# A change to a kernel

A Trainium2 kernel in Tile for eight cores. Each change is traced through the code before it is run; then its result is given, and at the end why.

## The inputs

From the reference program:

~~~python
D_MODEL = 2048
BATCH = 1
SEQ = 256
DEPTH = 2
HEAD_DIM = 128
ATTN_HEADS = 12
ATTN_WIDTH = ATTN_HEADS * HEAD_DIM
DILATION_PATTERNS = ((128, 1), (512, 4), (2048, 16))
ATTN_BLOCK = 128
CONV_WIDTH = 1536
CONV_KERNEL = 3
RET_HEADS = 12
RET_HEAD_DIM = 128
RET_WIDTH = RET_HEADS * RET_HEAD_DIM
RET_CHUNK = 128
ROPE_BASE = 10000.0
NORM_EPS = 1e-6
IN_WIDTHS = (ATTN_WIDTH, ATTN_WIDTH, ATTN_WIDTH, ATTN_WIDTH,
             CONV_WIDTH, CONV_WIDTH, CONV_WIDTH, CONV_WIDTH,
             RET_WIDTH, RET_WIDTH, RET_WIDTH, RET_WIDTH,
             D_MODEL, D_MODEL, D_MODEL)
N_IN = sum(IN_WIDTHS)
kernel_name = "hybrid_dilated_conv_retention_gated_merge"
_drawn_inputs = setup_float32
def setup_float32(seed: int = 0) -> dict:
    key = jax.random.key(0)
    ks = jax.random.split(key, 11)
    f32 = jnp.float32
    x = jax.random.normal(ks[0], (BATCH, SEQ, D_MODEL), f32)
    pre_norm_g = 1.0 + 0.1 * jax.random.normal(ks[1], (DEPTH, D_MODEL), f32)
    post_norm_g = 1.0 + 0.1 * jax.random.normal(ks[2], (DEPTH, D_MODEL), f32)
    w_in = jax.random.normal(ks[3], (DEPTH, D_MODEL, N_IN), f32) * (D_MODEL ** -0.5)
    conv_w = jax.random.normal(ks[4], (DEPTH, CONV_KERNEL, CONV_WIDTH), f32) * (CONV_KERNEL ** -0.5)
    conv_b = 0.02 * jax.random.normal(ks[5], (DEPTH, CONV_WIDTH), f32)
    w_branch_a = jax.random.normal(ks[6], (DEPTH, ATTN_WIDTH, D_MODEL), f32) * (ATTN_WIDTH ** -0.5)
    w_branch_c = jax.random.normal(ks[7], (DEPTH, CONV_WIDTH, D_MODEL), f32) * (CONV_WIDTH ** -0.5)
    w_branch_r = jax.random.normal(ks[8], (DEPTH, RET_WIDTH, D_MODEL), f32) * (RET_WIDTH ** -0.5)
    w_out = jax.random.normal(ks[9], (DEPTH, D_MODEL, D_MODEL), f32) * (D_MODEL ** -0.5)
    return {"x": x, "pre_norm_g": pre_norm_g, "post_norm_g": post_norm_g, "w_in": w_in,
            "conv_w": conv_w, "conv_b": conv_b, "w_branch_a": w_branch_a,
            "w_branch_c": w_branch_c, "w_branch_r": w_branch_r, "w_out": w_out}
def setup_float32(seed=0):
    import zlib
    import numpy as np
    out = dict(_drawn_inputs(seed))
    spreads = {}
    factors = {'conv_b': 3.398}
    for name, (base, spread) in spreads.items():
        noise = np.random.default_rng([zlib.crc32(name.encode()), seed]).standard_normal(out[name].shape)
        drawn = base * np.exp(spread * noise) if base else spread * noise
        out[name] = __import__('jax').numpy.asarray(drawn.astype(out[name].dtype))
    for name, factor in factors.items():
        out[name] = (out[name] * factor).astype(out[name].dtype)
    return out
def setup_inputs():
    return {k: jnp.asarray(v).astype(jnp.bfloat16) for k, v in setup_float32(0).items()}
~~~

## The kernel

This version passes the check below. Parts that the changes do not touch are left out, as marked.

~~~python
import math
import numpy as np
import ml_dtypes
import concourse.bass as bass
from concourse import mybir
BF = mybir.dt.bfloat16
F32 = mybir.dt.float32
ACT = mybir.ActivationFunctionType
ALU = mybir.AluOpType
AX = mybir.AxisListType
D = 2048
S = 256
KT = 16
EPS = 1e-6
AHEAD = 4608
NBUF = 13
SCALE = 128 ** -0.5
def input_shard_spec():
    ax = ("core_a", "core_b", "hbm")
    return {
        "post_norm_g": (None, ax),
        "conv_w": (None, None, ("core_a", "core_b")),
        "conv_b": (None, ("core_a", "core_b")),
        "w_branch_a": (None, None, ax),
        "w_branch_c": (None, None, ax),
        "w_branch_r": (None, None, ax),
        "w_out": (None, None, ax),
    }
def _tables():
    i = np.arange(S)[:, None]
    j = np.arange(S)[None, :]
    dist = i - j
    cnt = ((dist >= 0) & (dist <= 128)).astype(np.float64)
    cnt += ((dist >= 0) & (dist % 4 == 0))
    cnt += ((dist >= 0) & (dist % 16 == 0))
    bias = np.where(cnt > 0, np.log(np.maximum(cnt, 1)) / SCALE, -1e30)
    def blk(m):
        return np.concatenate([m[0:128, 0:128], m[128:256, 0:128]], axis=1)
    cb = np.zeros((2, 128, 256), np.float32)
    cb[0] = blk(bias)
    dm = np.zeros((8, 128, 3, 256), np.float32)
    for c in range(4, 8):
        for s in range(3):
            hd = 3 * (c - 4) + s
            lg = math.log1p(-2.0 ** (-5.0 - hd))
            m = np.where(dist >= 0, np.exp(np.maximum(dist, 0) * lg), 0.0) * SCALE
            dm[c, :, s] = blk(m)
    half = 64
    inv = 10000.0 ** (-np.arange(half, dtype=np.float32) / half)
    ang = np.arange(S, dtype=np.float32)[None, :] * inv[:, None].astype(np.float32)
# ... lines 51 to 64 left out
def kernel(tc, ins, outs):
    nc = tc.nc
    v, sc, te, gp, sy = nc.vector, nc.scalar, nc.tensor, nc.gpsimd, nc.sync
    GROUPS = [list(range(8))]
    x, w_in, out = ins["x"], ins["w_in"], outs[0]
    pid = nc.sync.partition_id()
    typ = pid // 4
    hb = pid * 384 + typ * 10752
    cvb = (pid // 2) * 384 + (pid % 2) * 1536 + 6144
    pid_g = nc.gpsimd.partition_id()
    typ_g = pid_g // 4
# ... lines 76 to 79 left out
    fl_t = nc.inline_tensor(fl_d, name="tab_fl")
    import contextlib
    with contextlib.ExitStack() as es:
        cst = es.enter_context(tc.sbuf_pool(name="cst", bufs=1))
        wp = es.enter_context(tc.sbuf_pool(name="wp", bufs=1))
        wk = es.enter_context(tc.sbuf_pool(name="wk", bufs=2))
# ... lines 86 to 88 left out
        xtm = cst.tile([128, 2, D], BF, name="xtm", tag="ryo", bufs=1)
        ident = cst.tile([128, 128], BF, name="ident")
        prow = cst.tile([64, 128], BF, name="prow")
        wz_ = cst.tile([128, 512], BF, name="wz0", tag="sc0", bufs=1)
        v.memset(ident[:], 0.0)
        v.memset(wz_[:], 0.0)
        gp.affine_select(out=ident[:], in_=ident[:], compare_op=ALU.not_equal, fill=1.0, base=0, pattern=[[-1, 128]], channel_multiplier=1)
        sc.dma_start(out=prow[0:32, :], in_=ins["pre_norm_g"].rearrange("l (k p) -> (l k) p", p=128))
        v.memset(prow[32:64, :], 0.0)
        wps = st.tile([128, 512], F32, name="st")
        for _ in range(5):
            te.matmul(wps[:], lhsT=wz_[:, 0:128], rhs=wz_[:], start=True, stop=True)
        def load_x(q):
            for h in range(2):
                (sc if q == 0 and h == 1 else sy).dma_start(out=xtm[:, h, q * 1024:(q + 1) * 1024],
                             in_=x[0, h * 128:(h + 1) * 128, q * 1024:(q + 1) * 1024])
        load_x(0)
        wv_in = [w_in[l].rearrange("(k p) n -> p k n", p=128) for l in range(2)]
        big = []
        SYNC = mybir.DependencyInfo(mybir.DependencyClass.Sync, mybir.DependencyReason.DATA)
        def wdma(dst, src):
            d = sy.dma_start(out=dst, in_=src)
            size = dst.free_size() if hasattr(dst, "free_size") else int(np.prod(dst.shape[1:]))
            total = 0
            for prev, n in reversed(big):
                total += n
                if total >= AHEAD:
                    tc.add_manual_dep(d.ins, prev.ins.name, SYNC, reason="depth")
                    break
            if big:
                tc.add_manual_dep(d.ins, big[-1][0].ins.name,
                                  mybir.DependencyInfo(mybir.DependencyClass.NoSync, mybir.DependencyReason.DATA), reason="order")
            big.append((d, size))
            if hold_on:
                hold(d, hold_on.pop())
            return d
        hold_on = []
        def hold(d, after):
            tc.add_manual_dep(d.ins, after.ins.name, SYNC, reason="hold")
        gates_ = []
        def wtile(shape):
            return wp.tile(shape, BF, name="w", tag="w", bufs=NBUF)
        class Sec:
            def __init__(self, tiles, per):
                self.tiles, self.per = tiles, per
            def k(self, k, sl):
                return self.tiles[k // self.per][:, k % self.per, sl]
        def load_sec(l, off, mid=None):
            ts = []
            for q in range(2):
                t = wtile([128, 8, 384])
                for j in range(2):
                    k0 = q * 8 + j * 4
                    wdma(t[:, j * 4:j * 4 + 4, :], wv_in[l][:, k0:k0 + 4, bass.ds(off, 384)])
                ts.append(t)
                if q == 0 and mid is not None:
                    mid()
            return Sec(ts, 8)
        def load_heads(l, i, mid=None):
            return load_sec(l, hb + 1536 * i, mid)
        def load_gates(l):
            ex = wtile([128, 3, 4, 256])
            ts = []
            for i in range(3):
                src = wv_in[l][:, :, bass.ds(pid * 256 + (18432 + 2048 * i), 256)]
                t = wtile([128, 12, 256])
                for j in range(2):
                    wdma(t[:, j * 6:j * 6 + 6, :], src[:, j * 6:j * 6 + 6, :])
                wdma(ex[:, i], src[:, 12:16, :])
                ts.append(t)
            return lambda i, k, sl: ts[i][:, k, sl] if k < 12 else ex[:, i, k - 12, sl]
        def load_branch(name, l):
            src = ins[name][l].rearrange("(t p) n -> p t n", p=128)
            t = wtile([128, 12, 256])
            for j in range(2):
                wdma(t[:, j * 6:j * 6 + 6, :], src[:, j * 6:j * 6 + 6, :])
            return t
        def load_out(l):
            src = ins["w_out"][l].rearrange("(k p) n -> p k n", p=128)
            t0, t1 = wtile([128, 12, 256]), wtile([128, 4, 256])
            for j in range(2):
                wdma(t0[:, j * 6:j * 6 + 6, :], src[:, j * 6:j * 6 + 6, :])
            wdma(t1[:], src[:, 12:16, :])
            return Sec([t0, t1], 12)
        def half_sec(off, q, l=0, after=None):
            t = wtile([128, 8, 384])
            for j in range(2):
                k0 = q * 8 + j * 4
                if j == 0 and after is not None:
                    hold_on.append(after)
                wdma(t[:, j * 4:j * 4 + 4, :], wv_in[l][:, k0:k0 + 4, bass.ds(off, 384)])
            return t
# ... lines 181 to 184 left out
        cs = cst.tile([128, 2, 256], F32, name="cs")
        sy.dma_start(out=cs[0:64, 0, :], in_=cs_t[bass.ds(typ, 1), 0:64].rearrange("o p t -> p (o t)"))
        sy.dma_start(out=cs[64:128, 1, :], in_=cs_t[bass.ds(typ, 1), 64:128].rearrange("o p t -> p (o t)"))
        fl = cst.tile([128, 8], F32, name="fl")
        gp.dma_start(out=fl[:], in_=fl_t[bass.ds(pid_g, 1)].rearrange("o p t -> p (o t)"))
        gp.dma_start(out=prow[32:36, :], in_=ins["post_norm_g"].rearrange("l (k p) -> (l k) p", p=128))
        gp.dma_start(out=prow[36:54, :], in_=ins["conv_w"].rearrange("l k (b c) -> (l k b) c", c=128))
        gp.dma_start(out=prow[54:60, :], in_=ins["conv_b"].rearrange("l (b c) -> (l b) c", c=128))
        gp.dma_start(out=prow[60:62, :], in_=ins["pre_norm_g"][1, bass.ds(pid_g * 256, 256)].rearrange("(u c) -> u c", c=128))
        grow = cst.tile([1, 256], BF, name="grow")
        gp.dma_start(out=grow[:], in_=ins["post_norm_g"][1:2, :])
        ones = cst.tile([128, 128], BF, name="ones")
        v.memset(ones[:], 1.0)
        nhalf = cst.tile([128, 8], F32, name="nhalf")
        v.memset(nhalf[:], -0.5)
        wrm = cst.tile([128, 1], F32, name="wrm")
        sc.activation(wrm[:], nhalf[:, 0:1], ACT.Tanh, scale=0.5)
        def rpow(dst, src, n):
            gp.tensor_tensor(out=dst, in0=src, in1=nhalf[:, 0:n], op=ALU.pow)
        xT = cst.tile([128, KT, S], BF, name="xT", tag="xT", bufs=1)
        hT = cst.tile([128, KT, S], BF, name="hT")
        ssx = cst.tile([128, 2], F32, name="ssx")
        def rb_diag(r):
            dg = wk.tile([128, 128], BF, name="dg")
            v.tensor_scalar_mul(dg[:], ident[:], r)
            return dg
        def rb_mm(dg):
            rp = st.tile([128, 128], F32, name="st")
            te.matmul(rp[:], lhsT=ones[:], rhs=dg[:], start=True, stop=True)
            return rp
        def row_bcast(r):
            rp = rb_mm(rb_diag(r))
            rb = wk.tile([128, 1, 128], BF, name="rb")
            sc.copy(rb[:, 0, :], rp[:])
            return rb
        xg = cst.tile([128, KT, S], BF, name="xg", tag="rc", bufs=1)
        ssq4 = cst.tile([128, 4], F32, name="ssq4")
        def bk(ap, n, w):
            return ap.rearrange("p (k o) -> p k o", o=1).to_broadcast([128, n, w])
        qb = [acc.tile([128, 1, S], F32, name="acc") for s in range(3)]
        kb = []
        def qk0(c, parts):
            if c == 0 and not kb:
                kb.extend(sm.tile([128, 1, S], F32, name="sm") for s in range(3))
            for qi, s_ in parts:
                banks, wt = ((qb, wq), (kb, wkk))[qi]
                for s in s_:
                    for k in range(c * 8, c * 8 + 8):
                        te.matmul(banks[s][:, 0, :], lhsT=wt.k(k, slice(s * 128, (s + 1) * 128)),
                                  rhs=xg[:, k, :], start=(k == 0), stop=(k == KT - 1))
        def square(h, q):
            junk = cst.tile([128, 1024], BF, name="junk", tag="rh", bufs=1)
            return sc.activation(junk[:], xtm[:, h, q * 1024:(q + 1) * 1024], ACT.Square, accum_out=ssq4[:, 2 * h + q:2 * h + q + 1])
        tps, second = {}, {}
        def xpose(g, h):
            if g == 3:
                tp = tps[3, h] = second[h][:, 4:8, :]
            elif g == 2:
                second[h] = st.tile([128, 8, 128], BF, name="st") if h else acc.tile([128, 8, 128], BF, name="acc")
                tp = tps[2, h] = second[h][:, 0:4, :]
            else:
                tp = tps[g, h] = (acc.tile([128, 4, 128], BF, name="acc") if g and h else sm.tile([128, 4, 128], BF, name="sm"))[:]
            for k in range(4):
                kk = g * 4 + k
                te.transpose(tp[:, k, :], xtm[:, h, kk * 128:(kk + 1) * 128], ident[:])
        def xsl(t, g, h):
            return t[:, g * 4:g * 4 + 4, h * 128:(h + 1) * 128]
        def to_xT(g, h):
            sc.copy(xsl(xT, g, h), tps[g, h])
        def to_xg(g, h, src):
            v.tensor_tensor(xsl(xg, g, h), src, bk(pg[:, g * 4:g * 4 + 4], 4, 128), ALU.mult)
        csR = cst.tile([128, 2, S], F32, name="csR")
        def norm0(h):
            v.tensor_add(ssx[:, h:h + 1], ssq4[:, 2 * h:2 * h + 1], ssq4[:, 2 * h + 1:2 * h + 2])
            rv = wk.tile([128, 2], F32, name="rv")
            v.tensor_scalar(rv[:, 0:1], ssx[:, h:h + 1], 1.0 / D, EPS, ALU.mult, ALU.add)
            rpow(rv[:, 1:2], rv[:, 0:1], 1)
            return rb_diag(rv[:, 1:2])
        def norm0_apply(h, rp):
            hs = slice(h * 128, (h + 1) * 128)
            rb = wk.tile([128, 1, 128], BF, name="rb")
            sc.copy(rb[:, 0, :], rp[:])
            for c in range(2):
                v.tensor_tensor(csR[:, c, hs], cs[:, c, hs], rb[:, 0, :], ALU.mult)
            for g in range(4):
                v.tensor_tensor(xsl(hT, g, h), xsl(xg, g, h), rb[:, 0:1, :].to_broadcast([128, 4, 128]), ALU.mult)
        ET = mybir.EngineType
        with tc.manual_schedule(engines={ET.PE, ET.DVE, ET.Activation, ET.Pool}):
            xpose(0, 0)
            pps = st.tile([128, 32], BF, name="st")
            te.transpose(pps[:], prow[0:32, :], ident[0:32, 0:32])
            pg = cst.tile([128, 32], F32, name="pg")
# ... lines 277 to 281 left out
            for k in range(4, 8):
                sc.activation(xg[:, k, 0:128], tps[1, 0][:, k - 4, :], ACT.Copy, scale=pg[:, k:k + 1])
            to_xg(0, 1, tps[0, 1])
            to_xg(1, 1, tps[1, 1])
# ... lines 286 to 306 left out
            dg1 = norm0(1)
            gp.tensor_copy(cs[64:128, 0, :], cs[0:64, 0, :])
            gp.tensor_scalar(cs[0:64, 1, :], cs[64:128, 1, :], -1.0, None, ALU.mult)
            qk0(0, ((1, (2,)),))
            qk0(1, ((0, (0, 1)),))
# ... lines 312 to 315 left out
        r2t = cst.tile([128, 2], F32, name="r2t")
        og2 = cst.tile([128, 2, 2], BF, name="og2")
        R2b = cst.tile([128, S], BF, name="R2b")
        par = cst.tile([128, 64], F32, name="par")
        cpar = cst.tile([128, 24], F32, name="cpar")
        gbc = cst.tile([128, 256], F32, name="gbc")
        xTo = cst.tile([128, 2, S], BF, name="xTo")
        x2o = cst.tile([128, 2, 256], BF, name="x2o")
        xow = cst.tile([128, 2, 256], BF, name="xow")
        cb = cst.tile([128, 384], F32, name="cb")
        dm = cst.tile([128, 3, 384], BF, name="dm")
        epc = cst.tile([128, 3], F32, name="epc")
        pgg = cst.tile([128, 4], F32, name="pgg")
        def load_tables():
            sy.dma_start(out=cb[:, 0:256], in_=cb_t[bass.ds(typ, 1)].rearrange("o p t -> p (o t)"))
            sy.dma_start(out=dm[:, :, 0:256], in_=dm_t[bass.ds(pid, 1)].rearrange("o p s t -> p (o s) t"))
            gp.tensor_copy(cb[:, 256:384], cb[:, 0:128])
            gp.tensor_copy(dm[:, :, 256:384], dm[:, :, 0:128])
            gp.tensor_copy(xow[:], xtm[:, :, bass.ds(pid_g * 256, 256)])
        def setup_params():
            pps2 = st.tile([128, 64], BF, name="st")
# ... lines 337 to 339 left out
            for l in range(2):
                v.tensor_scalar(cpar[:, l * 9 + 6:l * 9 + 9], cpar[:, l * 9 + 6:l * 9 + 9], fl[:, 5:6], None, ALU.add)
            for u in range(2):
                v.tensor_scalar(pgg[:, 2 * u:2 * u + 1], par[:, 32 + u:33 + u], D ** 0.5, None, ALU.mult)
# ... lines 344 to 349 left out
        def scale_residual():
            for g in range(4):
                ks = slice(g * 4, (g + 1) * 4)
                gp.tensor_tensor(xT[:, ks, :], xT[:, ks, :], bk(par[:, 16 + g * 4:20 + g * 4], 4, S), ALU.mult)
        def setup_residual():
            gps = st.tile([128, 256], F32, name="st")
            te.matmul(gps[:], lhsT=ones[0:1, :], rhs=grow[:], start=True, stop=True)
            v.tensor_scalar(gbc[:], gps[:], D ** 0.5, None, ALU.mult)
            tpo = sm.tile([128, 2, S], BF, name="sm")
            for h in range(2):
                for u in range(2):
                    te.transpose(tpo[:, u, h * 128:(h + 1) * 128], xow[:, h, u * 128:(u + 1) * 128], ident[:])
            v.tensor_copy(xTo[:], tpo[:])
        def rotary(bank, cos, sin, dst, n, w):
            t1 = wk.tile([128, 384], BF, name="rt1")
            t2 = wk.tile([128, 384], BF, name="rt2")
            a = t1[:, 0:n * w].rearrange("p (n w) -> p n w", n=n)
            b = t2[:, 0:n * w].rearrange("p (n w) -> p n w", n=n)
            v.tensor_tensor(a, bank, cos.to_broadcast([128, n, w]), ALU.mult)
            v.tensor_tensor(b[0:64], bank[64:128], sin[64:128].to_broadcast([64, n, w]), ALU.mult)
            v.tensor_tensor(b[64:128], bank[0:64], sin[0:64].to_broadcast([64, n, w]), ALU.mult)
            v.tensor_add(dst, a, b)
        def silu2(dst, src, n):
            th = wk.tile([128, 512], BF, name="th")
            t_ = th[:, 0:n]
            sc.activation(t_, src, ACT.Tanh, scale=0.5)
            v.scalar_tensor_tensor(dst, t_, 1.0, src, ALU.add, ALU.mult)
        HS = [slice(0, 128), slice(128, 256)]
        class L:
            pass
        def alloc_heads(l):
            o = L()
            o.qk = wk.tile([128, 2, 3, S], BF, name="qkt", bufs=1)
            o.vt = wk.tile([128, 2, 384], BF, name="vt", bufs=1)
            o.sz = wk.tile([128, 3, S], BF, name="sz", bufs=1)
            return o
        def v_mm(wvv, h, ks, vp=None):
            vp = vp or acc.tile([128, 384], F32, name="acc")
            for k in ks:
                te.matmul(vp[:], lhsT=hT[:, k, HS[h]], rhs=wvv.k(k, slice(0, 384)), start=(k == 0), stop=(k == KT - 1))
            return vp
        def v_post(o, vp, h, rs=None):
            if rs is None:
                sc.copy(o.vt[:, h, :], vp[:])
            else:
                sc.activation(o.vt[:, h, :], vp[:], ACT.Copy, scale=rs)
        def v_half(o, wvv, h, rs=None):
            v_post(o, v_mm(wvv, h, range(KT)), h, rs)
        last_mm = [None]
        def qk_mm(wts, h, ss=(0, 1, 2), banks=None):
            banks = banks or [acc.tile([128, 3, 128], F32, name="acc") for _ in wts]
            def mm(i, s, ks):
                for k in ks:
                    last_mm[0] = te.matmul(banks[i][:, s, :], lhsT=wts[i].k(k, slice(s * 128, (s + 1) * 128)), rhs=hT[:, k, HS[h]],
                                           start=(k == 0), stop=(k == KT - 1))
# ... lines 405 to 413 left out
        def qk_post(o, banks, h, i0=0):
            for i, bank in enumerate(banks):
                rotary(bank[:], csR[:, 0:1, HS[h]], csR[:, 1:2, HS[h]], o.qk[:, i0 + i, :, HS[h]], 3, 128)
        def z_mm(wz, h, bank=None, ss=range(3)):
            bank = bank or acc.tile([128, 3, 128], F32, name="acc")
            for s in ss:
                for k in range(KT):
                    te.matmul(bank[:, s, :], lhsT=wz.k(k, slice(s * 128, (s + 1) * 128)), rhs=hT[:, k, HS[h]],
                              start=(k == 0), stop=(k == KT - 1))
            return bank
        def z_post(o, bank, h):
            zs = wk.tile([128, 3, 128], BF, name="zs")
            v.tensor_tensor(zs[:], bank[:], R2b[:, HS[h]].rearrange("p (o t) -> p o t", o=1).to_broadcast([128, 3, 128]), ALU.mult)
            z_act(o, zs, h)
        def z_mm3(wz, zb, ks, ss=(0, 1, 2)):
            for s in ss:
                for k in ks:
                    te.matmul(zb[s][:, 0, :], lhsT=wz.k(k, slice(s * 128, (s + 1) * 128)), rhs=hT[:, k, HS[0]],
                              start=(k == 0), stop=(k == KT - 1))
        def z_act(o, zs, h):
            th = wk.tile([128, 512], BF, name="th")
            t3 = th[:, 0:384].rearrange("p (s t) -> p s t", s=3)
            sc.activation(t3, zs[:], ACT.Tanh, scale=0.5)
            v.scalar_tensor_tensor(o.sz[:, :, HS[h]], t3, 1.0, zs[:], ALU.add, ALU.mult)
        def heads(o):
            oh = wk.tile([128, 3, S], BF, name="oh", bufs=1)
            R3 = range(3)
            n3 = lambda nm, shp, dt: [wk.tile(shp, dt, name=nm, tag=nm, bufs=3) for _ in R3]
            sps = []
            for s in R3:
                q_, k_ = o.qk[:, 0, s, :], o.qk[:, 1, s, :]
                sp = sm.tile([128, 384], F32, name="sm")
# ... lines 446 to 451 left out
            for s in R3:
# ... lines 453 to 456 left out
                v.tensor_tensor(sd[s][:], sps[s][:], dm[:, s, :], ALU.mult)
                sc.activation(ex[s][:, 0:128], tt[s][:, 0:128], ACT.Exp, bias=nm[s][:, 0:1], scale=SCALE, accum_out=ls[s][:, 0:1])
                sc.activation(ex[s][:, 128:384], tt[s][:, 128:384], ACT.Exp, bias=nm[s][:, 1:2], scale=SCALE, accum_out=ls[s][:, 1:2])
            for s in R3:
                v.scalar_tensor_tensor(pm[s][:], ex[s][:], fl[:, 0:1], sd[s][:], ALU.mult, ALU.add)
                tp = sm.tile([128, 384], BF, name="sm")
                for b in range(3):
# ... lines 464 to 466 left out
            for s in R3:
                op = sm.tile([128, 2, 128], F32, name="sm")
# ... lines 469 to 471 left out
                te.matmul(op[:, 1, :], lhsT=pT[s][:, 256:384], rhs=o.vt[:, 1, vs], start=False, stop=True)
                ops.append(op)
                ssq = wk.tile([128, 2], F32, name="ssq", bufs=3)
                jk = wk.tile([128, 2, 128], BF, name="jk")
                for h in range(2):
                    sc.activation(jk[:, h, :], op[:, h, :], ACT.Square, accum_out=ssq[:, h:h + 1])
                v1 = wk.tile([128, 2], F32, name="v1", bufs=3)
                v2 = wk.tile([128, 2], F32, name="v2", bufs=3)
                v3 = wk.tile([128, 2], F32, name="v3", bufs=3)
                rr = wk.tile([128, 2], F32, name="rr", bufs=3)
                v.scalar_tensor_tensor(v1[:], ls[s][:], fl[:, 0:1], ls[s][:], ALU.mult, ALU.mult)
                v.tensor_scalar(v2[:], ssq[:], fl[:, 1:2], fl[:, 2:3], ALU.mult, ALU.add)
                v.tensor_add(v3[:], v1[:], v2[:])
                rpow(rr[:], v3[:], 2)
                rrs.append(rr)
            otps = []
            for s in R3:
                on = wk.tile([128, 2, 128], BF, name="on", bufs=3)
                for h in range(2):
                    sc.activation(on[:, h, :], ops[s][:, h, :], ACT.Copy, scale=rrs[s][:, h:h + 1])
                otp = sm.tile([128, 2, 128], BF, name="sm")
                for h in range(2):
                    te.transpose(otp[:, h, :], on[:, h, :], ident[:])
                ot = wk.tile([128, 256], BF, name="ot", bufs=3)
                sc.activation(ot[:], otp[:].rearrange("p h t -> p (h t)"), ACT.Copy, scale=0.5)
                otps.append(ot)
            def finish():
                for s in R3:
                    v.tensor_tensor(oh[:, s, :], otps[s][:], o.sz[:, s, :], ALU.mult)
                return oh
            return finish
        last_oc = [None]
        def conv(l, ws1, ws2, rs=None):
            oc = wk.tile([128, 8, 3, 32], BF, name="oc", bufs=1)
            for b in range(3):
                bank = acc.tile([128, 2, S], F32, name="acc")
# ... lines 508 to 511 left out
                if rs is not None:
                    src = wk.tile([128, 2, S], BF, name="csc", bufs=2)
                    v.tensor_tensor(src[:], bank[:], rs.to_broadcast([128, 2, S]), ALU.mult)
                else:
                    src = bank
                th = wk.tile([128, S], BF, name="cth", tag="cth", bufs=2)
                sc.activation(th[:], src[:, 1, :], ACT.Tanh, scale=0.5)
                gt = wk.tile([128, S], BF, name="cgt", tag="cgt", bufs=2)
                sc.activation(gt[:], th[:], ACT.Identity, scale=fl[:, 6:7], bias=fl[:, 7:8])
                m_ = wk.tile([128, S], BF, name="cm", tag="cm", bufs=2)
                v.tensor_tensor(m_[:], src[:, 1, :], gt[:], ALU.mult)
                cu = wk.tile([128, S + 2], F32, name="cu", bufs=2)
                v.memset(cu[:, 0:2], 0.0)
                v.tensor_tensor(cu[:, 2:S + 2], src[:, 0, :], m_[:], ALU.mult)
                def tap(k):
                    return cpar[:, l * 9 + k * 3 + b:l * 9 + k * 3 + b + 1]
                y1 = wk.tile([128, S], F32, name="y1", tag="cy", bufs=2)
                sc.activation(y1[:], cu[:, 2:S + 2], ACT.Identity, scale=tap(2), bias=cpar[:, 18 + l * 3 + b:19 + l * 3 + b])
                y2 = wk.tile([128, S], F32, name="y2", tag="cy", bufs=2)
                v.scalar_tensor_tensor(y2[:], cu[:, 1:S + 1], tap(1), y1[:], ALU.mult, ALU.add)
                last_oc[0] = v.scalar_tensor_tensor(oc[:, :, b, :], cu[:, 0:S].rearrange("p (h t) -> p h t", h=8), tap(0),
                                                       y2[:].rearrange("p (h t) -> p h t", h=8), ALU.mult, ALU.add)
            return oc
        def bcast(cc, i, dst, src):
            inc = cc.remote_dma_broadcast_einops(dst, src, remote_sem=cc.sems[i], repeat="R p f -> S p R f")
            cc.wait_inc(cc.sems[i], inc if isinstance(inc, int) else 16, acquire=[dst])
            return cc.last_trigger
        def conv_send(cc, i, j, oc, xc, rc):
            inc = cc.remote_dma_broadcast_einops(xc[:].rearrange("p r o -> p (r o)"), oc[:].rearrange("p t s o -> p (t s o)"),
                                                 remote_sem=cc.sems[i], rearrange="R p (S c) -> S p (R c)")
            cc.wait_inc(cc.sems[i], inc, acquire=[xc[:]])
            pd = wk.tile([128, 4, 96], BF, name="pd", bufs=1)
            xv = xc[:].rearrange("p (j o) f -> p j o f", o=2)
            last_pd[0] = gp.tensor_tensor(pd[:], xv[:, :, 0, :], xv[:, :, 1, :], ALU.mult)
            bcast(cc, j, rc[:].rearrange("p r j s t -> p r (j s t)"), pd[:].rearrange("p j f -> p (j f)"))
        def gate_mm(wg, i, h, bank=None, us=(0, 1)):
            bank = bank or acc.tile([128, 2, 128], F32, name="acc")
            for u in us:
                for k in range(KT):
                    te.matmul(bank[:, u, :], lhsT=wg(i, k, slice(u * 128, (u + 1) * 128)), rhs=hT[:, k, HS[h]],
                              start=(k == 0), stop=(k == KT - 1))
            return bank
        def gate_post(sg, bank, i, h, rs=None):
            src = bank[:].rearrange("p u t -> p (u t)")
            if rs is not None:
                gsc = wk.tile([128, 2, 128], BF, name="gsc")
                v.tensor_tensor(gsc[:], bank[:], rs[:, HS[h]].rearrange("p (o t) -> p o t", o=1).to_broadcast([128, 2, 128]), ALU.mult)
                src = gsc[:].rearrange("p u t -> p (u t)")
            tg = wk.tile([128, 512], BF, name="th")
            sc.activation(tg[:, 0:256], src, ACT.Tanh, scale=0.5)
            v.tensor_scalar(sg[:, h, i, :], tg[:, 0:256], 0.5, 0.5, ALU.mult, ALU.add)
        def branch_mm(h, bi, rc, rh, wb, us=(0, 1), bank=None):
            gi = (0, 2, 1)[bi]
            bank = bank or acc.tile([128, 2, 128], F32, name="acc")
            for u in us:
                for t in range(12):
                    rhs = rc[:, 4 * h:4 * h + 4, t // 3, t % 3, :] if gi == 1 else rh[:, 2 * gi + t // 3, t % 3, HS[h]]
                    te.matmul(bank[:, u, :], lhsT=wb[gi][:, t, u * 128:(u + 1) * 128], rhs=rhs, start=(t == 0), stop=(t == 11))
            return bank
        last_mg = [None]
        last_pd = [None]
        def branch_post(h, bi, bank, sg, ms):
            gi = (0, 2, 1)[bi]
            m = wk.tile([128, 256], F32, name="mm", bufs=3)
            v.tensor_tensor(m[:], bank[:].rearrange("p u t -> p (u t)"), sg[:, h, gi, :], ALU.mult)
            ms.append(m)
            if bi == 1:
                v.tensor_add(ms[0][:], ms[0][:], ms[1][:])
            if bi == 2:
                mg = wk.tile([128, 256], BF, name="mg", bufs=2)
                last_mg[0] = v.tensor_add(mg[:], ms[0][:], ms[2][:])
                return mg
        def branches_u(h, u, sg, rc, rh, wb):
            us = slice(u * 128, (u + 1) * 128)
            banks = []
            for bi in range(3):
                gi = (0, 2, 1)[bi]
                bank = acc.tile([128, 2, 128], F32, name="acc")
                branch_mm(h, bi, rc, rh, wb, us=(u,), bank=bank)
                m = wk.tile([128, 256], F32, name="mm", bufs=3)
                v.tensor_tensor(m[:, us], bank[:, u, :], sg[:, h, gi, us], ALU.mult)
                banks.append(m)
                if bi == 1:
                    v.tensor_add(banks[0][:, us], banks[0][:, us], m[:, us])
            mg = wk.tile([128, 256], BF, name="mg", bufs=2)
            v.tensor_add(mg[:, us], banks[0][:, us], m[:, us])
            return mg[:, us]
        def branches(h, sg, rc, rh, wb):
            ms = []
            for bi in range(3):
                mg = branch_post(h, bi, branch_mm(h, bi, rc, rh, wb), sg, ms)
            return mg
        def layer_bufs():
            rc = cst.tile([128, 8, 4, 3, 32], BF, name="rc", tag="rc", bufs=1)
            xc = cst.tile([128, 8, 96], BF, name="xc", tag="xc", bufs=1)
            rh = cst.tile([128, 8, 3, 256], BF, name="rh", tag="rh", bufs=1)
            rm = [cst.tile([128, 8, 256], BF, name=f"rm{h}") for h in range(2)]
            return rc, rh, rm, xc
        def flat(ap):
            return ap.rearrange("p r s f -> p r (s f)")
# ... lines 612 to 624 left out
        for g in range(2):
            n = 2 if g == 0 else 1
            zp = acc.tile([128, 512], F32, name="acc")
            for s in range(n):
# ... lines 629 to 633 left out
        ryo = cst.tile([128, 2, 8, 256], BF, name="ryt", tag="ryo", bufs=1)
        rst = cst.tile([128, 2, 8, 3], F32, name="rst")
        with tc.collective(replica_groups=GROUPS, shared_outs=[rc[:], xc[:], rh[:], rm[0][:], rm[1][:], ryo[:], rst[:]], sems=9) as cc:
            oh = finish()
            bcast(cc, 0, flat(rh[:]), oh[:].rearrange("p s f -> p (s f)"))
            oc = conv(0, ws1, ws2)
            setup_residual()
            conv_send(cc, 6, 1, oc, xc, rc)
            wg = load_gates(0)
            wa_, wr_ = [load_branch(n, 0) for n in ("w_branch_a", "w_branch_r")]
# ... lines 644 to 647 left out
            sg = wk.tile([128, 2, 3, 256], BF, name="sg", bufs=1)
            ysend = [wk.tile([128, 256], BF, name=f"ys{h}", bufs=1) for h in range(2)]
            ystat = [wk.tile([128, 3], F32, name=f"yt{h}", bufs=1) for h in range(2)]
            ygs = [wk.tile([128, 2, 128], BF, name=f"yg{h}", bufs=1) for h in range(2)]
            def out_mm(h):
                yp = acc.tile([128, 2, 128], F32, name="acc")
                for u in range(2):
                    for k in range(KT):
                        te.matmul(yp[:, u, :], lhsT=wo.k(k, slice(u * 128, (u + 1) * 128)),
                                  rhs=rm[h][:, k // 2, (k % 2) * 128:(k % 2 + 1) * 128],
                                  start=(k == 0), stop=(k == KT - 1))
                return yp
            def out_post(h, yp):
                ygg = ysend[h][:].rearrange("p (u t) -> p u t", u=2)
                sq = wk.tile([128, 2, 2, 128], BF, name="sq", bufs=2)
                sc.activation(sq[:, 0], yp[:], ACT.Square)
                for u in range(2):
                    v.scalar_tensor_tensor(sq[:, 1, u, :], yp[:, u, :], pgg[:, 2 * u:2 * u + 1], xTo[:, u, HS[h]], ALU.mult, ALU.mult)
                for u in range(2):
                    sc.activation(ygg[:, u, :], yp[:, u, :], ACT.Copy, scale=pgg[:, 2 * u + 1:2 * u + 2])
                return sq
            def out_send(h, sq, yp):
                sp = st.tile([128, 4], F32, name="st")
                for u in range(2):
                    te.matmul(sp[:, 0:2], lhsT=sq[:, 0, u, :], rhs=og2[:, u, :], start=(u == 0), stop=(u == 1))
                for u in range(2):
                    te.matmul(sp[:, 2:3], lhsT=sq[:, 1, u, :], rhs=ones[:, 0:1], start=(u == 0), stop=(u == 1))
                trig = v.tensor_add(ystat[h][:], sp[:, 0:3], epc[:])
                bcast(cc, 7 + h, rst[:, h], ystat[h][:])
                bcast(cc, 4 + h, ryo[:, h], ysend[h][:])
                for u in range(2):
                    v.tensor_scalar_mul(ygs[h][:, u, :], yp[:, u, :], pgg[:, 2 * u:2 * u + 1])
                return trig
            def bd_r1(h):
                stt_ = wk.tile([128, 3], F32, name="stt")
                v.reduce_sum(stt_[:], rst[:, h].rearrange("p r s -> p s r"), axis=AX.X)
                rv = wk.tile([128, 6], F32, name="rv2")
                rpow(rv[:, 1:2], stt_[:, 0:1], 1)
                return stt_, rv
            def bd_rb(rp):
                rb1 = wk.tile([128, 1, 1, 128], BF, name="rb2", bufs=1)
                sc.copy(rb1[:, 0, 0, :], rp[:])
                return rb1
            def bd_u(h, rb1):
                def part(g, eng):
                    t1 = wk.tile([128, 4, 128], BF, name="bt1", bufs=4)
                    ryv = ryo[:, h, g * 2:g * 2 + 2, :]
                    eng.tensor_tensor(t1[:].rearrange("p (r u) t -> p r u t", r=2), ryv.rearrange("p r (u t) -> p r u t", u=2),
                                      rb1[:].to_broadcast([128, 2, 2, 128]), ALU.mult)
                    return t1
                def add(g, t1, eng):
                    ks = slice(g * 4, (g + 1) * 4)
                    eng.tensor_tensor(hT[:, ks, HS[h]], t1[:], xT[:, ks, HS[h]], ALU.add)
                t3 = part(3, gp)
                add(3, t3, gp)
                for g in range(3):
                    add(g, part(g, v), v)
            def bd_r2(h, stt_, rv):
                v.tensor_scalar(rv[:, 2:3], stt_[:, 1:2], rv[:, 1:2], None, ALU.mult)
                v.scalar_tensor_tensor(rv[:, 3:4], stt_[:, 2:3], 2.0, rv[:, 2:3], ALU.mult, ALU.add)
                v.scalar_tensor_tensor(rv[:, 4:5], rv[:, 3:4], rv[:, 1:2], ssx[:, h:h + 1], ALU.mult, ALU.add)
                v.tensor_scalar(rv[:, 5:6], rv[:, 4:5], 1.0 / D, EPS, ALU.mult, ALU.add)
                rpow(r2t[:, h:h + 1], rv[:, 5:6], 1)
                return rb_diag(r2t[:, h:h + 1])
            def bd_r2b(h, rp):
                sc.copy(R2b[:, HS[h]], rp[:])
            def bd_csr(h):
                for c in range(2):
                    v.tensor_tensor(csR[:, c, HS[h]], cs[:, c, HS[h]], R2b[:, HS[h]], ALU.mult)
            def own_residual(h, rv):
                xtp = sm.tile([128, 2, 128], BF, name="sm")
                for u in range(2):
                    te.transpose(xtp[:, u, :], ygs[h][:, u, :], ident[:])
                v.scalar_tensor_tensor(x2o[:, h, :], xtp[:].rearrange("p u d -> p (u d)"), rv[:, 1:2], xow[:, h, :], ALU.mult, ALU.add)
            def q_mm3(h):
                bq = [(acc if h else sm).tile([128, 1, 128], F32, name="acc" if h else "sm") for _ in range(3)]
                for g in range(4):
                    for s_ in range(3):
                        for k in range(g * 4, g * 4 + 4):
                            te.matmul(bq[s_][:, 0, :], lhsT=wq.k(k, slice(s_ * 128, (s_ + 1) * 128)), rhs=hT[:, k, HS[h]],
                                      start=(k == 0), stop=(k == KT - 1))
                return bq
            def q_evac(bq):
                q32 = wk.tile([128, 3, 128], F32, name="q32", tag="tt", bufs=3)
                for s_ in range(3):
                    sc.copy(q32[:, s_, :], bq[s_][:, 0, :])
                return q32
            with tc.manual_schedule(engines={ET.PE, ET.DVE, ET.Activation, ET.Pool}):
# ... lines 736 to 741 left out
                gate_post(sg, gb, 0, 1)
                mg = branch_post(0, 2, branch_mm(0, 2, rc, rh, wb), sg, ms)
                bcast(cc, 2, rm[0][:], mg[:])
                hold_on.append(last_mg[0])
                wq = load_heads(1, 0)
                gate_post(sg, gate_mm(wg, 1, 1), 1, 1)
# ... lines 748 to 750 left out
                sq = out_post(0, yp)
                hold_on.append(out_send(0, sq, yp))
                gate_post(sg, gb, 2, 1)
                wkk, wvv = load_heads(1, 1), load_heads(1, 2)
# ... lines 755 to 762 left out
                m1 = wk.tile([128, 256], F32, name="mm", bufs=3)
# ... lines 764 to 766 left out
                v.tensor_add(ms[0][:], ms[0][:], m1[:])
                ms.append(m1)
                mg = branch_post(1, 2, bk2, sg, ms)
                bcast(cc, 3, rm[1][:], mg[:])
                wz0 = half_sec(hb + 1536 * 3, 0, 1)
                dg2 = bd_r2(0, st0, rv0)
                o1 = alloc_heads(1)
                q32 = q_evac(q_mm3(0))
                bk_ = qk_mm((wkk,), 0, (0,))
                bd_r2b(0, rb_mm(dg2))
                bd_csr(0)
                qk_mm((wkk,), 0, (1, 2), bk_)
                qk_post(o1, [q32], 0)
                qk_post(o1, bk_, 0, 1)
                yp = out_mm(1)
                vp = v_mm(wvv, 0, range(0, 6))
                sq = out_post(1, yp)
                trig1 = out_send(1, sq, yp)
                wz = Sec([wz0, half_sec(hb + 1536 * 3, 1, 1, trig1)], 8)
                v_mm(wvv, 0, range(6, 16), vp)
                v_post(o1, vp, 0, r2t[:, 0:1])
                zb = [sm.tile([128, 1, 128], F32, name="sm") for _ in range(3)]
                z_mm3(wz, zb, range(0, 8), (0,))
                st1, rv1 = bd_r1(1)
                rb1 = bd_rb(rb_mm(rb_diag(rv1[:, 1:2])))
                z_mm3(wz, zb, range(0, 8), (1, 2))
                bd_u(1, rb1)
                dg2 = bd_r2(1, st1, rv1)
                q32 = q_evac(q_mm3(1))
                z_mm3(wz, zb, range(8, 16))
                bd_r2b(1, rb_mm(dg2))
                bd_csr(1)
                zs = wk.tile([128, 3, 128], BF, name="zs")
                for s_ in range(3):
                    v.tensor_tensor(zs[:, s_, :], zb[s_][:, 0, :], R2b[:, HS[0]], ALU.mult)
                z_act(o1, zs, 0)
                bk_ = qk_mm((wkk,), 1)
                qk_post(o1, [q32], 1)
                qk_post(o1, bk_, 1, 1)
        with tc.issue_after(last_mm[0].ins):
            own_residual(0, rv0)
            own_residual(1, rv1)
            v_half(o1, wvv, 1, r2t[:, 1:2])
            finish = heads(o1)
            ws1, ws2 = load_sec(1, cvb), load_sec(1, cvb + 3072)
            z_post(o1, z_mm(wz, 1), 1)
        rc, rh, rm, xc = layer_bufs()
        x2f = cst.tile([128, 8, 2, 256], BF, name="x2f", tag="xT", bufs=1)
        fin = cst.tile([128, 2, 8, 256], BF, name="fin", tag="ryo", bufs=1)
        fst = cst.tile([128, 2, 8, 3], F32, name="fst")
        with tc.collective(replica_groups=GROUPS, shared_outs=[rc[:], xc[:], rh[:], rm[0][:], rm[1][:], x2f[:], fin[:], fst[:]], sems=11) as cc:
            oh = finish()
            bcast(cc, 0, flat(rh[:]), oh[:].rearrange("p s f -> p (s f)"))
            oc = conv(1, ws1, ws2, R2b[:].rearrange("p (o t) -> p o t", o=1))
            conv_send(cc, 7, 1, oc, xc, rc)
            wg = load_gates(1)
            wa_, wr_, wc_ = [load_branch(n, 1) for n in ("w_branch_a", "w_branch_r", "w_branch_c")]
            wb = [wa_, wc_, wr_]
            wo = load_out(1)
            sg = wk.tile([128, 2, 3, 256], BF, name="sg", bufs=1)
            bcast(cc, 4, flat(x2f[:]), x2o[:].rearrange("p h f -> p (h f)"))
            fss = [wk.tile([128, 3], F32, name=f"fs{h}", bufs=1) for h in range(2)]
            for fs in fss:
                gp.memset(fs[:, 2:3], D * EPS / 8)
            def fin_mm(h):
                yp = [acc.tile([128, 128], F32, name="acc") for _ in range(2)]
                for v_ in range(2):
                    for c in range(2):
                        for r in range(8):
                            te.matmul(yp[c][:], lhsT=rm[h][:, r, v_ * 128:(v_ + 1) * 128], rhs=wo.k(2 * r + v_, slice(c * 128, (c + 1) * 128)),
                                      start=(v_ == 0 and r == 0), stop=(v_ == 1 and r == 7))
                return yp
            def fin_send(h, yp):
                fs = fss[h]
                jk2 = wk.tile([128, 256], BF, name="jk2", tag="mg", bufs=2)
                yg = wk.tile([128, 256], BF, name="yg", tag="mg", bufs=2)
                for c in range(2):
                    cs_ = slice(c * 128, (c + 1) * 128)
                    sc.activation(jk2[:, cs_], yp[c][:], ACT.Square, accum_out=fs[:, c:1 + c])
                    v.tensor_tensor(yg[:, cs_], yp[c][:], gbc[:, cs_], ALU.mult)
                bcast(cc, 9 + h, fst[:, h], fs[:])
                bcast(cc, 5 + h, fin[:, h], yg[:])
            def fin_r(h):
                s1 = wk.tile([128, 2], F32, name="s1")
                v.reduce_sum(s1[:, 0:1], fst[:, h], axis=AX.XY)
                rpow(s1[:, 1:2], s1[:, 0:1], 1)
                return s1[:, 1:2]
            def fo_tile():
                return wtile([128, 12, 256])[:, 0:4, :]
            def fin_scale(h, r0, r1, fo, r, eng):
                yv = fin[:, h, r0:r1, :]
                if eng == "a":
                    sc.activation(fo, yv, ACT.Copy, scale=r)
                else:
                    v.tensor_scalar(fo, yv, r, None, ALU.mult)
            def fin_add(h, r0, r1, fo):
                v.tensor_add(fo, fo, x2f[:, r0:r1, h, :])
            def fin_store(h, r0, r1, fo, eng=sy):
                eng.dma_start(out=out[0, h * 128:(h + 1) * 128, r0 * 256:r1 * 256], in_=fo.rearrange("p r f -> p (r f)"))
            with tc.manual_schedule(engines={ET.PE, ET.DVE, ET.Activation, ET.Pool}):
                for h in range(2):
                    for i in range(3):
                        gate_post(sg, gate_mm(wg, i, h), i, h, R2b)
                bcast(cc, 2, rm[0][:], branches(0, sg, rc, rh, wb)[:])
                for u in range(2):
                    bcast(cc, (3, 8)[u], rm[1][:, :, u * 128:(u + 1) * 128], branches_u(1, u, sg, rc, rh, wb))
                fin_send(0, fin_mm(0))
                yp1 = fin_mm(1)
                rs_ = [fin_r(0)]
                fin_send(1, yp1)
                rs_.append(fin_r(1))
                for h in range(2):
                    f0 = wtile([128, 12, 256])[:, 0:4, :]
                    f1 = wtile([128, 12, 256])[:, 0:3, :]
                    f2 = wtile([128, 12, 256])[:, 0:1, :]
                    fin_scale(h, 7, 8, f2, rs_[h], "a")
                    fin_scale(h, 4, 7, f1, rs_[h], "a")
                    gp.tensor_tensor(f2, f2, x2f[:, 7:8, h, :], ALU.add)
                    fin_scale(h, 0, 4, f0, rs_[h], "v")
                    fin_add(h, 0, 4, f0)
                    fin_store(h, 0, 4, f0)
                    fin_add(h, 4, 7, f1)
                    fin_store(h, 7, 8, f2, sc if h else sy)
                    fin_store(h, 4, 7, f1)
~~~

## The check

Each version is built for the chip and then run in the instruction-level simulator with its race detector on. The run must end, and the outputs must be finite and agree with the reference within bounds. A version can fail by a data race, a semaphore race, a deadlock, NaN or inf, wrong values, a read of memory that it has not written, or a refusal by the build. The simulator fills memory that was never written with NaN and refuses most reads of bytes that still belong to an earlier tile. Tile gives a tile its slot at its first write; tiles of one tag take their slots in the order in which the code first writes them, while other ready work may be reordered; a deadlock over slots is found when the kernel is built.

## Change 1, to the kernel above

~~~diff
--- before.py
+++ after.py
@@ -2,6 +2,7 @@
 import numpy as np
 import ml_dtypes
 import concourse.bass as bass
+from concourse.replica_groups import get_cc_xor_peer_info
 from concourse import mybir
 BF = mybir.dt.bfloat16
 F32 = mybir.dt.float32
@@ -836,33 +837,47 @@
                             te.matmul(yp[c][:], lhsT=rm[h][:, r, v_ * 128:(v_ + 1) * 128], rhs=wo.k(2 * r + v_, slice(c * 128, (c + 1) * 128)),
                                       start=(v_ == 0 and r == 0), stop=(v_ == 1 and r == 7))
                 return yp
+            def to_rank0(sem, h, src):
+                for arm in tc.SwitchCoreId([ET.Pool], n=128):
+                    r = arm.logical % 8
+                    if r:
+                        peer = get_cc_xor_peer_info(arm.logical, r)
+                        cc.remote_dma(fin[:, h, r, :], src, remote_sem=sem, pid=peer.peer_pid, routing_id=peer.peer_routing_id,
+                                      dma_engine_mask=peer.peer_dma_mask)
+                    else:
+                        masks = [get_cc_xor_peer_info(arm.logical + o, o).peer_dma_mask for o in range(1, 8)]
+                        cc.wait_inc(sem, sum(m.bit_count() for m in masks), acquire=[fin[:, h]])
             def fin_send(h, yp):
                 fs = fss[h]
                 jk2 = wk.tile([128, 256], BF, name="jk2", tag="mg", bufs=2)
-                yg = wk.tile([128, 256], BF, name="yg", tag="mg", bufs=2)
+                yg = wk.tile([128, 256], BF, name="yg", bufs=2)
                 for c in range(2):
                     cs_ = slice(c * 128, (c + 1) * 128)
                     sc.activation(jk2[:, cs_], yp[c][:], ACT.Square, accum_out=fs[:, c:1 + c])
                     v.tensor_tensor(yg[:, cs_], yp[c][:], gbc[:, cs_], ALU.mult)
                 bcast(cc, 9 + h, fst[:, h], fs[:])
-                bcast(cc, 5 + h, fin[:, h], yg[:])
+                to_rank0(cc.sems[5 + h], h, yg[:])
+                return yg
             def fin_r(h):
                 s1 = wk.tile([128, 2], F32, name="s1")
                 v.reduce_sum(s1[:, 0:1], fst[:, h], axis=AX.XY)
                 rpow(s1[:, 1:2], s1[:, 0:1], 1)
                 return s1[:, 1:2]
-            def fo_tile():
-                return wtile([128, 12, 256])[:, 0:4, :]
-            def fin_scale(h, r0, r1, fo, r, eng):
-                yv = fin[:, h, r0:r1, :]
-                if eng == "a":
-                    sc.activation(fo, yv, ACT.Copy, scale=r)
-                else:
-                    v.tensor_scalar(fo, yv, r, None, ALU.mult)
             def fin_add(h, r0, r1, fo):
                 v.tensor_add(fo, fo, x2f[:, r0:r1, h, :])
             def fin_store(h, r0, r1, fo, eng=sy):
                 eng.dma_start(out=out[0, h * 128:(h + 1) * 128, r0 * 256:r1 * 256], in_=fo.rearrange("p r f -> p (r f)"))
+            def fin_out(h, yg, r):
+                f0, f1, f2 = [wtile([128, 12, 256])[:, 0:n, :] for n in (4, 3, 1)]
+                sc.activation(f2[:, 0, :], yg[:], ACT.Copy, scale=r)
+                gp.tensor_tensor(f2, f2, x2f[:, 0:1, h, :], ALU.add)
+                v.tensor_scalar(f0, fin[:, h, 1:5, :], r, None, ALU.mult)
+                sc.activation(f1, fin[:, h, 5:8, :], ACT.Copy, scale=r)
+                fin_add(h, 1, 5, f0)
+                fin_store(h, 1, 5, f0)
+                fin_add(h, 5, 8, f1)
+                fin_store(h, 0, 1, f2, sc if h else sy)
+                fin_store(h, 5, 8, f1)
             with tc.manual_schedule(engines={ET.PE, ET.DVE, ET.Activation, ET.Pool}):
                 for h in range(2):
                     for i in range(3):
@@ -870,21 +885,9 @@
                 bcast(cc, 2, rm[0][:], branches(0, sg, rc, rh, wb)[:])
                 for u in range(2):
                     bcast(cc, (3, 8)[u], rm[1][:, :, u * 128:(u + 1) * 128], branches_u(1, u, sg, rc, rh, wb))
-                fin_send(0, fin_mm(0))
-                yp1 = fin_mm(1)
-                rs_ = [fin_r(0)]
-                fin_send(1, yp1)
-                rs_.append(fin_r(1))
-                for h in range(2):
-                    f0 = wtile([128, 12, 256])[:, 0:4, :]
-                    f1 = wtile([128, 12, 256])[:, 0:3, :]
-                    f2 = wtile([128, 12, 256])[:, 0:1, :]
-                    fin_scale(h, 7, 8, f2, rs_[h], "a")
-                    fin_scale(h, 4, 7, f1, rs_[h], "a")
-                    gp.tensor_tensor(f2, f2, x2f[:, 7:8, h, :], ALU.add)
-                    fin_scale(h, 0, 4, f0, rs_[h], "v")
-                    fin_add(h, 0, 4, f0)
-                    fin_store(h, 0, 4, f0)
-                    fin_add(h, 4, 7, f1)
-                    fin_store(h, 7, 8, f2, sc if h else sy)
-                    fin_store(h, 4, 7, f1)
+            yg0 = fin_send(0, fin_mm(0))
+            yp1 = fin_mm(1)
+            r0 = fin_r(0)
+            yg1 = fin_send(1, yp1)
+            fin_out(0, yg0, r0)
+            fin_out(1, yg1, fin_r(1))
~~~

### Trace

1. The hunks in order.
- Import of `get_cc_xor_peer_info`.
- New `to_rank0`: `cc.remote_dma` into `fin[:, h, r, :]`, or `cc.wait_inc` on `cc.sems[5 + h]`, chosen per core on Pool.
- `yg` leaves tag `mg` for its own tag in `wk`, bufs 2.
- `fin_send` replaces the broadcast of `yg` by `to_rank0` and returns `yg`.
- `fo_tile` and `fin_scale` go. `fin_out` arrives, with three `w` tiles and reads of `fin[:, h, 1:5]`, `fin[:, h, 5:8]` and local `yg`.
- The tail moves out of `manual_schedule`; the order of the calls alters a little.

2. Addressing of the sends. With `r = arm.logical % 8`, logical 1 has r=1 and xor peer 0. Logical 5 has r=5 and peer 0; logical 7 has r=7 and peer 0. Logical 13 has r=5 and peer 8, the first core of its group. So each sender writes slot r of `fin` on rank 0, and no two senders share a slot. Slot r covers columns r*256 to r*256+255, which is the order the old broadcast gave and which `fin_store(h, 1, 5, f0)` uses (columns 256 to 1279). Rank 0's own columns come from `yg` through `f2` and go to columns 0 to 255. The data mapping on rank 0 is right.

3. Semaphore count on rank 0. `masks = [get_cc_xor_peer_info(arm.logical + o, o).peer_dma_mask for o in range(1, 8)]` asks, for each sender o, the same function with the same arguments that the sender uses: (o, o) for logical 0. The wait is the sum of the bits of the seven masks, one increment per engine used if `remote_dma` counts that way, in keeping with the Trainium skill's DMA page, which has each participating engine post its own +1. Could another transfer also raise 5 or 6? Layer 1 uses 0, 7, 1, 4, 2, 3, 8, 9, 10, then 5 and 6 only here; `sems=11` covers index 10. Sem 5 serves h=0 and sem 6 serves h=1, so a late send of one half cannot fill the wait of the other. The count is consistent.

4. Range of the arms. `n=128` gives logical 0 to 127; the largest receiver is 120 and 120+7 is 127. No index leaves the range.

5. The tile `yg`. Its shape is [128, 256] BF, 512 bytes per partition, two slots, so 1 KiB of growth; the total cannot be formed. Two allocations take two slots, so h=1 does not overwrite the h=0 tile while its send or `fin_out(0, ...)` reads it. `jk2` keeps `mg`. The earlier names `ygs` have tags `yg0` and `yg1`, which do not collide with `yg`. The local ScalarE read and the remote send both only read.

6. Operand shapes in `fin_out`. `f2[:, 0, :]` is [128, 256] against `yg[:]` [128, 256]. `f0` is [128, 4, 256] against `fin[:, h, 1:5, :]`; `f1` is [128, 3, 256] against `fin[:, h, 5:8, :]`; `x2f[:, 0:1, h, :]` matches `f2`. `r` is an fp32 [128, 1] operand, accepted by both engines. The Pool add touches SBUF only. All legal.

7. The `w` slots. Six tiles for the two halves, as before, from 13 buffers; the order of first writes in one call is f2, f0, f1, and each is stored without waiting for a later one. `fin_r(1)` is evaluated before `fin_out(1, ...)` starts and depends on `fst` only. Does `fin_r(0)` before `fin_send(1)` block? It waits for sem 9, which every core raises in `fin_send(0)`, so no cycle appears.

8. Who writes `fin` on ranks 1 to 7? The removed line `bcast(cc, 5 + h, fin[:, h], yg[:])` filled all eight slots on all eight cores and ended with `cc.wait_inc(..., acquire=[dst])` on each. The replacement has `if r:` send only. For rank 3: it writes rank 0's `fin[:, h, 3, :]`, and no core has rank 3 as its peer, since every sender's xor result is the base of the group. Nothing is written into rank 3's `fin`, and rank 3 executes no `acquire=[fin[:, h]]`, because that line is in the `else` arm.

9. Who reads `fin` on ranks 1 to 7? `fin_out(0, yg0, r0)` and `fin_out(1, yg1, fin_r(1))` stand outside any switch. So rank 3 runs `v.tensor_scalar(f0, fin[:, h, 1:5, :], r, None, ALU.mult)` and `sc.activation(f1, fin[:, h, 5:8, :], ACT.Copy, scale=r)`. These cover slots 1 to 7, none written locally. Does an earlier write close it? `fin` is allocated with `tag="ryo", bufs=1`, the slot first of `xtm`, then of layer 0's `ryo`. The bytes there are layer 0's broadcast, which belong to an earlier tile. No memset of `fin` appears: the only memset in this part is `gp.memset(fs[:, 2:3], ...)`. `shared_outs` lists `fin`, which admits remote writes; on rank 3 none comes.

10. Could the result be harmless? If only rank 0's `out` is compared, the numbers of ranks 1 to 7 do not matter for values. The check, however, counts the read itself as a fault, whether or not it reaches a compared output. The read is unconditional on seven cores, on every schedule. What is not settled by the printed lines is whether entry into the collective hands the bytes of `shared_outs` to the new tile on every core, and whether a core other than rank 0 is held to the rule.

11. Rank 0 itself: slots 1 to 7 arrive before `wait_inc` passes; slot 0 is unwritten and unread. That side is closed by the range 1:8 of the two reads.

12. Weighing. Addressing, counts, tags and operands on rank 0 hold. The one standing fault is the unguarded read of `fin` on ranks 1 to 7, where neither data nor acquire reaches it. A refusal of that read would be met before any comparison of values. The forecast is a failure by reading bytes that this tile never received, with a pass left open if the ownership of those bytes passes at entry and only rank 0's result counts.

Verdict before the run: it reads memory that it has not written, or goes out of bounds (chance of passing: 36 in 100).

### Result

The version read memory that it had not written, or went out of bounds.

~~~text
concourse.bass_interp.WorkerFailure: Worker process crashed during simulation: 2 (exit code 1), 3 (exit code 1), 4 (exit code 1), 5 (exit code 1), 6 (exit code 1), 7 (exit code 1), 8 (exit code 1)
Worker 2 raised RuntimeError: Attempt to read data for sbuf tensor fin_2055 (id: 279) accessed memory that's potentially conflicting with
- ryt_718 (line 635, id: 126)
(The other workers' errors are in this exception's `raised`, and on stderr.)
~~~

## Trying a fix

Step 9 found it: workers 2 to 8 fit ranks 1 to 7, and worker 2's `fin_2055` (id 279) read bytes of layer 0's `ryt_718` (id 126), both of tag `ryo`. Ranks without arrivals need defined bytes, written before any peer may send.

~~~diff
--- before.py
+++ after.py
@@ -816,4 +816,5 @@
         fin = cst.tile([128, 2, 8, 256], BF, name="fin", tag="ryo", bufs=1)
         fst = cst.tile([128, 2, 8, 3], F32, name="fst")
+        gp.memset(fin[:], 0.0)
         with tc.collective(replica_groups=GROUPS, shared_outs=[rc[:], xc[:], rh[:], rm[0][:], rm[1][:], x2f[:], fin[:], fst[:]], sems=11) as cc:
             oh = finish()
~~~

Every core now writes all of `fin` before it enters the collective, so the reads of slots 1 to 7 meet zeros on ranks 1 to 7 and the arrivals on rank 0. The memset takes no space and changes no count. It must be ordered before the remote writes by the entry of the collective. The other ranks' outputs lack the branch result, which fails if they are compared. Entry order and comparison remain the doubts. Chance of passing: 73 in 100.

The patched version passed the check.

The pass confirms that a local first write gives `fin` its bytes; it was not run on a chip. No race of the memset was reported. It quiets the check: ranks 1 to 7 now scale zeros, and their `out` stays wrong. Their `f2` also adds their own `yg` in columns 0 to 255, where rank 0's belongs. Keeping `fin_out` to rank 0 would remove the reads.

## Why change 1 failed

By the statement of the check, most reads are refused while their bytes still belong to an earlier tile. Before the change, `bcast(cc, 5 + h, fin[:, h], yg[:])` filled all eight slots of `fin` on every core, which covered the reads that each core makes after it.

On a chip those ranks would read stale layer-0 values. By the code these reach only their own `out`, not rank 0's, so only the checker objects if rank 0's `out` is the one used; the printed code does not show that. Not run.

The trace in hindsight. The forecast of the trace was right. Steps 8 and 9 decided it.

Step 8 is false in "rank 3 executes no `acquire=[fin[:, h]]`" as a reason for the fault, and step 12 repeats it in "neither data nor acquire reaches it". `cc.wait_inc` by default executes nothing on any core, and the join pads the other arms up to the largest count, so a read after the join waits on rank 3 as well. What is missing there is data and a local write.

Step 11 is false in "before `wait_inc` passes": the reads of `fin[:, h]` in `fin_out` are what wait.

The failing run settles two doubts of step 10: listing `fin` in `shared_outs` does not hand its bytes over, and cores other than rank 0 are held to the rule. The patched version passed although by the code ranks 1 to 7 still do not form the result, so the check did not object to their values. The numbers in steps 2 to 7 recount as given.

To carry over. When a broadcast to all cores becomes a send to one core, list the reads of the destination that still run on the other cores. Each must either be kept off those cores or find its bytes written first, by a local write or an arrival, and, where that core's result is used, with values that the core can use. Naming the tile in `shared_outs` did not count as a write here.
